# A change to a kernel

A Trainium2 kernel in raw Bass. Each change is traced through the code before it is run; then its result is given, and at the end why.

## The inputs

From the reference program:

~~~python
D_MODEL = 1024
BATCH = 1
SEQ = 512
DEPTH = 2
GRID_W = 64
CTX_LEN = 256
HEAD_DIM = 64
ROPE_BASE = 10000.0
EPS = 1e-6
NEG_INF = -1e30
ATTN_SCALE = HEAD_DIM ** -0.5
Q_BLOCK = 128
CHUNK = 128
A_GROUPS = 4
A_GROUP_DIM = 128
A_WIDTH = A_GROUPS * A_GROUP_DIM
B_HEADS = 4
B_QK_WIDTH = 2 * B_HEADS * HEAD_DIM
B_V_DIM = 2 * HEAD_DIM
B_V_WIDTH = B_HEADS * B_V_DIM
KV_START = 2 * A_WIDTH + B_QK_WIDTH
EVEN_IN = 2 * A_WIDTH + 2 * B_QK_WIDTH + B_V_WIDTH
EVEN_OUT = A_WIDTH + B_V_WIDTH
C_HEADS = 16
C_KV_HEADS = 4
C_GROUP = C_HEADS // C_KV_HEADS
WINDOW = 128
C_Q_WIDTH = C_HEADS * HEAD_DIM
C_KV_WIDTH = C_KV_HEADS * HEAD_DIM
C_IN = C_Q_WIDTH + 2 * C_KV_WIDTH
FFN_HIDDEN = ((8 * D_MODEL + 3 * 256 - 1) // (3 * 256)) * 256
N_EVEN = (DEPTH + 1) // 2
N_ODD = DEPTH // 2
ALPHA = (2 * DEPTH) ** 0.25
BETA = (8 * DEPTH) ** -0.25
LN_EPS = 1e-6
D_FF = ((math.ceil(8 * D_MODEL / 3) + 255) // 256) * 256
RWKV_HEAD = 64
D_A = 3 * D_MODEL // 4
H_A = D_A // RWKV_HEAD
def setup_inputs(seed=0):
    out = dict(first_inputs(seed))
    for name, value in second_inputs(seed + 1).items():
        if name != "x":
            out[name + "_2"] = value
    return out
def setup_inputs(seed=0):
    import zlib
    import numpy as np
    out = dict(_drawn_inputs(seed))
    spreads = {}
    factors = {'norm1_g': 8.0,
     'norm2_g': 6.718,
     'sgu_b': 3.604,
     'diff_lq1': 200.0,
     'diff_lk1': 4.423,
     'diff_lq2': 4.447,
     'diff_subln_g': 8.0,
     'odd_sink': 8.0,
     'final_g': 2.812,
     'ctx_2': 14.806,
     'ada_b_2': 5.44,
     'ev_w2_2': 8.0,
     'ev_a0_2': 8.0,
     'ev_a2_2': 6.339,
     'ev_k_k_2': 170.932,
     'ev_k_a_2': 6.936,
     'ev_r_k_2': 3.054,
     'ev_lnx_g_2': 200.0,
     'ev_lnx_b_2': 200.0,
     'ev_pool_scale_2': 37.187,
     'od_rpb_2': 64.0}
    for name, (base, spread) in spreads.items():
        noise = np.random.default_rng([zlib.crc32(name.encode()), seed]).standard_normal(out[name].shape)
        drawn = base * np.exp(spread * noise) if base else spread * noise
        out[name] = __import__('jax').numpy.asarray(drawn.astype(out[name].dtype))
    for name, factor in factors.items():
        out[name] = (out[name] * factor).astype(out[name].dtype)
    return out
~~~

## The kernel

This version passes the check below. Parts that the changes do not touch are left out, as marked.

~~~python
import math
from contextlib import ExitStack
import concourse.bass as bass
from concourse import mybir
F32 = mybir.dt.float32
F32R = mybir.dt.float32r
ALU = mybir.AluOpType
ACT = mybir.ActivationFunctionType
AX = mybir.AxisListType
P = 128
D = 1024
KC = D // P
LAT, CTX = 512, 256
TOK = LAT + CTX
HEAD = 64
# ... lines 16 to 18 left out
HALF = FC // 2
SIDE = 4
# ... lines 21 to 25 left out
LAM_INIT = 0.8 - 0.6 * math.exp(-0.3 * 0)
SCALE = HEAD ** -0.5
RC = 64
NCH = TOK // RC
# ... lines 30 to 46 left out
ROWCOL = {"lam": 0, "sink": 256, "sgu_b": 272}
NROWS = 784
class Stage:
    def __init__(self, k, name):
        self.k, self.name = k, name
# ... lines 52 to 65 left out
    def sb(self, name, shape, dtype=F32):
        return self.k.tmp.enter_context(self.k.nc.sbuf_tensor(f"{self.name}_{self.k.stage_no}_{name}", shape, dtype))
# ... lines 68 to 75 left out
class Feed:
    def __init__(self, k, plan, ring, name):
        self.plan, self.at = plan, 0
        self.ring = ring
        self.landed = [k.nc.alloc_semaphore(f"{name}_landed{s}") for s in range(RING)]
        self.used = [k.nc.alloc_semaphore(f"{name}_used{s}") for s in range(RING)]
        base = [0] * RING
        self.base = []
        for _, n, pattern in plan:
            self.base.append(list(base))
            for slot, *_ in pattern:
                base[slot] += n
# ... lines 88 to 90 left out
        before = self.base[stage][slot] + sum(1 for e in pattern[:j] if e[0] == slot)
        return slot, before, sum(1 for e in pattern if e[0] == slot)
    def issue(self, sp, stage, i, ahead=None, only=None):
        for j, (slot, src, mul, off) in enumerate(self.plan[stage][2]):
# ... lines 95 to 103 left out
            sp.dma_start(self.ring[:, slot, 0:w], t).then_inc(self.landed[slot], 16)
    def program(self, sp, side=None):
        s = self.at
        n = self.plan[s][1]
        self.issue(sp, s, 0, ahead=False)
# ... lines 109 to 120 left out
        slot, before, per = self.count(self.at, j)
# ... lines 122 to 125 left out
    def wait_done(self, eng, i, j):
        slot, before, per = self.count(self.at, j)
        eng.wait_ge(self.used[slot], per * i + before + 1)
class Split:
    def __init__(self, k, st, slots, width=KC * P):
        self.k, self.slots = k, slots
        self.high = st.sb("high", [P, slots, width], F32R)
        self.low = st.sb("low", [P, slots, width], F32R)
        self.products, self.high_ready = st.sem("products"), st.sem("high_ready")
    def start(self, pe):
        pe.sem_inc(self.products, self.slots)
    def entry(self, i, j, base):
        return len(self.k.feed.plan[self.k.feed.at][2]) * i + base + j
    def write_high(self, act, i, j, base=0):
        feed = self.k.feed
        slot, before, per = feed.count(feed.at, j)
        w = feed.plan[feed.at][2][j][1].shape[2]
        act.wait_ge(feed.landed[slot], 16 * per * i + 16 * (before + 1))
        act.wait_ge(self.products, self.entry(i, j, base) + 1)
        act.activation(self.high[:, j % self.slots, 0:w], feed.ring[:, slot, 0:w], ACT.Copy).then_inc(self.high_ready, 1)
    def write_low(self, pool, i, j, base=0):
        feed = self.k.feed
        slot, before, per = feed.count(feed.at, j)
        w = feed.plan[feed.at][2][j][1].shape[2]
        pool.wait_ge(self.high_ready, self.entry(i, j, base) + 1)
        pool.tensor_tensor(self.low[:, j % self.slots, 0:w], feed.ring[:, slot, 0:w],
                           self.high[:, j % self.slots, 0:w].bitcast(F32), ALU.subtract).then_inc(feed.used[slot], 1)
    def wait(self, pe, i, j):
        feed = self.k.feed
        slot, before, per = feed.count(feed.at, j)
        pe.wait_ge(feed.used[slot], per * i + before + 1)
        return j % self.slots
    def wait_done(self, eng, i, j, base=0):
        eng.wait_ge(self.products, self.entry(i, j, base) + 1 + self.slots)
    def products_of(self, pe, dst, weights, values, first=True, last=True):
# ... lines 161 to 164 left out
class ModulationProducts:
    def __init__(self, k, st, names):
        self.k, self.names = k, names
        self.vec = st.sb("mod_vec", [P, KC, 32])
        self.pick4, self.pick = st.sb("mod_pick4", [P, 4, 2]), st.sb("mod_pick", [P, 2])
        self.zeroed, self.vec_ready = st.sem("mod_zeroed"), st.sem("mod_vec_ready")
        self.pick_landed, self.pick_ready = st.sem("mod_pick_landed"), st.sem("mod_pick_ready")
    def load(self, sp):
        picked = self.k.io["ident"].rearrange("p (q r) -> p q r", q=4)[:, :, 0:2]
        sp.dma_start(self.pick4[:, :, :], picked).then_inc(self.pick_landed, 16)
    def scalar(self, act):
        act.wait_ge(self.zeroed, 1)
        for s, name in enumerate(self.names):
            ins = act.activation(self.vec[:, :, s], col(self.k, name, 0, KC), ACT.Silu)
        ins.then_inc(self.vec_ready, 1)
    def vector(self, dve):
        dve.memset(self.vec[:, :, :], 0.0).then_inc(self.zeroed, 1)
        dve.wait_ge(self.pick_landed, 16)
        for q in (0, 2):
            dve.tensor_tensor(self.pick4[:, q, :], self.pick4[:, q, :], self.pick4[:, q + 1, :], ALU.add)
        dve.drain()
        dve.tensor_tensor(self.pick[:, :], self.pick4[:, 0, :], self.pick4[:, 2, :], ALU.add).then_inc(self.pick_ready, 1)
    def product(self, pe, acc, c, weights):
        q = c % 4
        return pe.matmul(acc[32 * q:32 * q + 32, :], self.vec[:, c, :], weights, start=c < 4, stop=c >= 4)
# ... lines 190 to 209 stand in the diff
            side.done(mm, j)
    def copy(self, dve, i, group):
        self.k.side.wait_done(dve, i, 3)
# ... lines 213 to 218 stand in the diff
            pe.wait_ge(self.products.pick_ready, 1)
# ... lines 220 to 230 stand in the diff
    pass
def program(nc, io, out):
    k = K()
    k.nc = nc
    k.io = io
    k.stage_no = 0
    with ExitStack() as ctx:
        def sb(name, shape):
            return ctx.enter_context(nc.sbuf_tensor(name, shape, F32))
        k.h = sb("h", [P, KC, TOK])
        k.ring = sb("ring", [P, RING, SLOT])
        k.small = sb("small", [P, NSMALL])
        k.mod, k.mod_next = sb("mod_even", [P, 6 * KC, 2]), sb("mod_odd", [P, 6 * KC, 2])
        k.ones = sb("ones", [P, P])
        k.eps = sb("eps", [P, 2])
        k.ps = ctx.enter_context(nc.psum_tensor("ps", [P, 8, 512], F32))
# ... lines 247 to 254 left out
        k.feed = Feed(k, weight_plan(io), k.ring, "weights")
        k.side = Feed(k, side_plan(io), None, "side")
        first = max(s.num for s in k.side.used) + 1
        k.sem_pools = [range(first, first + 58), range(first + 58, first + 116)]
        k.padded = nc.dram_tensor("padded_bias", (16 * DR, PADW), F32).ap()
        k.saved_h = nc.dram_tensor("saved_h", (P, KC, TOK), F32).ap()
# ... lines 261 to 267 stand in the diff
            project_in(k, "diff_in", DIFF_WORK, 5, TOK, rope=True)
        with ExitStack() as k.tmp:
            diff_attention(k)
        project_out(k, TOK, 2, True)
        with channel_mixer(k):
            feed_forward(k, TOK, 5, True, lambda st: rms_stream(k, st, TOK, "ffn", 0), ("c", "cc"), col(k, "ada_b", 48, 48))
# ... lines 274 to 304 left out
class mixer:
    def __init__(self, k, split, mo_tokens, qkv=None, lora=False):
        self.k, self.split, self.mo_tokens, self.qkv, self.lora = k, split, mo_tokens, qkv, lora
    def __enter__(self):
# ... lines 309 to 317 left out
        if self.lora:
            wide = lambda name: k.mo_stack.enter_context(k.nc.sbuf_tensor(f"{name}{k.stage_no}", [P, 2, TOK], F32R))
            k.lora = (wide("lora_high"), wide("lora_low"), k.mo_stack.enter_context(k.nc.sbuf_tensor(f"lora_gate{k.stage_no}", [P, TOK], F32)))
# ... lines 321 to 325 left out
class channel_mixer(mixer):
    def __init__(self, k):
        self.k = k
# ... lines 329 to 342 left out
                  [("v", [20, 21, 22, 23], 4)] + NEIGHBOUR_FEATURES[11:16])
LORA_ORDER = (3, 4, 0, 1, 2)
# ... lines 345 to 351 stand in the diff
        return [part for h in range(2) for part in (
# ... lines 353 to 356 left out
    return [
        ada(io["ada0"]),
# ... lines 359 to 366 left out
        ("neighbour", 1, [(j % RING, nw, 0, tile) for j, tile in enumerate(entry_tiles(NEIGHBOUR_WORK))]),
# ... lines 368 to 374 stand in the diff
    a = COL[name][0] + at
    return k.small[:, a:a + n]
def region(k, r, n=TOK):
    return k.psf[:, 1024 * r:1024 * r + n]
def load_inputs(k):
    with Stage(k, "load") as st:
# ... lines 381 to 391 left out
def store(k, out):
    with Stage(k, "store") as st:
        @st.block.sync
# ... lines 395 to 408 stand in the diff
        @st.block.sync
        def _(sp):
            products.load(sp)
# ... lines 412 to 423 left out
        def _(pe):
            def turn(g):
                pe.wait_ge(rows_copied, g + 1)
                for n in range(4):
                    mm = products.turn(pe, outs, 8 * g + 2 * n, rows[:, g % 2, :], n)
                mm.then_inc(turned, 1)
            pe.wait_ge(products.vec_ready, 1)
            for g in range(GROUPS):
                if g >= 2:
                    pe.wait_ge(rows_copied, g - 1)
                for j in range(RING):
                    slot = feed.wait(pe, g, j)
                    for c_ in range(KC):
                        mm = products.product(pe, acc[:, g % 2, j * P:(j + 1) * P], c_, k.ring[:, slot, c_ * P:(c_ + 1) * P])
                    feed.done(mm, j)
                if g == 1:
# ... lines 440 to 448 stand in the diff
        def _(dve):
            products.vector(dve)
            for g in range(GROUPS):
                feed.wait_done(dve, g, RING - 1)
# ... lines 453 to 465 stand in the diff
                 zeros[0:120, 0:PADW].unsqueeze(1).to_broadcast([120, 2, PADW])).then_inc(k.bias_sem, 16)
# ... lines 467 to 479 left out
        mm = pe.matmul(k.ps[32 * i:32 * i + 32, bank, 0:q], k.ones[:, 0:32], values[:, q * i:q * (i + 1)], start=first, stop=last)
    return mm
class StreamSums:
    def __init__(self, k, st, tokens, bank, updated, base, squares=None):
        self.k, self.tokens, self.bank, self.updated, self.base, self.sq = k, tokens, bank, updated, base, squares
        self.squared, self.summed = st.sem("stream_squared"), st.sem("stream_summed")
    def scalar(self, act, c):
        act.wait_ge(self.updated, self.base + c + 1)
        if c >= len(self.sq):
            act.wait_ge(self.summed, c - len(self.sq) + 1)
        act.activation(self.sq[c % len(self.sq)], self.k.h[:, c, 0:self.tokens], ACT.Square).then_inc(self.squared, 1)
    def tensor(self, pe, c):
        if self.sq:
            pe.wait_ge(self.squared, c + 1)
            values = self.sq[c % len(self.sq)]
        else:
            pe.wait_ge(self.updated, self.base + c + 1)
            values = self.k.h[:, c, 0:self.tokens]
        quarter_sums(self.k, pe, self.bank, values, self.tokens // 4, c == 0, c == KC - 1).then_inc(self.summed, 1)
class TokenSums:
    def __init__(self, k, st, tokens):
        self.k, self.n, self.q = k, tokens, tokens // 4
        self.pick, self.picks_ready = st.sb("pick", [P, 4, P], F32R), st.sem("picks_ready")
        self.factor = st.sb("factor", [P, self.q])
        self.high, self.low = st.sb("factor_high", [P, self.q], F32R), st.sb("factor_low", [P, self.q], F32R)
    def build(self, act):
        act.activation(self.pick[:, :, :], self.k.ones[:, :].unsqueeze(1).to_broadcast([P, 4, P]), ACT.Copy, scale=0.0)
        act.drain()
        for i in range(4):
            rows = slice(32 * i, 32 * i + 32)
# ... lines 510 to 531 left out
class NormedStream:
    def __init__(self, k, st, tokens, scale_at, shift_at, gain, offset=None, kept=False, context=False, by_columns=False,
# ... lines 534 to 538 left out
        self.sums = None if rooted else TokenSums(k, st, self.normed)
        self.sq = st.sb("norm_sq", [P, 4, TOK]) if squares is None else squares
        self.gains, self.shifts = st.sb("norm_gains", [P, KC, 2]), st.sb("norm_shifts", [P, KC, 2])
        self.bank, self.root = bank, region(k, r, self.normed)
# ... lines 543 to 556 left out
    def load(self, sp):
        if self.context:
            sp.dma_start(self.k.h[:, :, LAT:TOK], self.k.io["ctx2"]).then_inc(self.landed, 16)
# ... lines 560 to 566 left out
    def gpsimd(self, pool, only=None):
        k, n = self.k, self.tokens
        for c in self.by_pool if only is None else (only,):
            pool.wait_ge(self.high_ready, c + 1)
            pool.tensor_tensor(k.hn[1][:, c, 0:n], self.sq[:, c % 4, 0:n], k.hn[0][:, c, 0:n].bitcast(F32),
                               ALU.subtract).then_inc(self.low_pool, 1)
    def tensor(self, pe):
        n = self.normed
        if self.offset is not None:
            pe.wait_ge(self.mean_split, 1)
            self.sums.spread(pe, self.root).then_inc(self.mean_spread, 1)
            for c in range(KC):
                pe.wait_ge(self.squared, c + 1)
                self.sums.add(pe, self.bank, self.sq[:, c % 4, 0:n], c == 0, c == KC - 1).then_inc(self.summed, 1)
        pe.wait_ge(self.split_ready, 1)
        self.sums.spread(pe, self.root).then_inc(self.spread, 1)
# ... lines 583 to 589 left out
    def scalar(self, act):
        if self.offset is not None:
            self.sums.build(act)
            self.squares(act)
        self.roots(act)
        if self.offset is None:
            self.sums.build(act)
# ... lines 597 to 599 left out
    def high(self, act, chunks=range(KC)):
        k = self.k
        for c in chunks:
# ... lines 603 to 605 left out
            for a, b, s in spans(self.tokens):
# ... lines 607 to 609 left out
                if self.by_columns and a == 0:
                    grid, groups = dst.rearrange("p (j r c) -> p j r c", r=8, c=8), by_groups(src)
# ... lines 612 to 646 left out
        n, sums = self.normed, self.sums
# ... lines 648 to 652 left out
    def vector(self, dve, weights=None):
        if self.offset is not None:
            self.centre(dve)
            dve.wait_ge(self.summed, KC)
        if self.rooted:
            self.prepare(dve)
        else:
            self.factor(dve, self.prepare)
        if weights:
            weights()
        self.apply(dve)
    def factor(self, dve, meanwhile=None):
        sums = self.sums
# ... lines 666 to 752 left out
        sums = TokenSums(k, st, tokens)
# ... lines 754 to 799 left out
def tile_products(k, pe, i, j, dst, src, tokens, split=None, chunks=range(KC), first=True, last=True):
# ... lines 801 to 827 left out
        mm = split.products_of(pe, dst, (src[0][:, c, ts], src[1][:, c, ts]),
                               (split.high[:, slots, cols], split.low[:, slots, cols]), c == 0, c == KC - 1)
# ... lines 830 to 837 left out
        sums = StreamSums(k, st, tokens, 6, updated, 0, [sq[:, 0, :], sq[:, 1, :]] if squares else None)
# ... lines 839 to 911 left out
def feed_forward(k, tokens, gate_at, squares, stream, next_c=None, next_bias=None):
    feed, side = k.feed, k.side
    FIRST, UP, DOWN = 2, 4 * (HALF // 2), 8
    with ExitStack() as k.tmp, Stage(k, "feed") as st:
# ... lines 916 to 924 left out
        if next_c:
            side.ring = st.sb("side_ring", [P, SIDE, KC * P])
            sm = SideModulation(k, st, next_c)
        sums = StreamSums(k, st, tokens, 4, y_free, 10, [gate] if squares else None)
# ... lines 929 to 962 left out
        def _(pe):
            split.start(pe)
            for h in range(2):
# ... lines 966 to 1002 left out
                mm.then_inc(split.products, 1)
# ... lines 1004 to 1012 left out
        def _(act):
            act.sem_inc(gated, 1)
            for h in range(2):
                (first, e), (up, e1), (down, e2) = sections(h)
                def store_high(n):
                    act.wait_ge(multiplied, n + (HALF * h + 2))
                    act.activation(hid[0][:, bass.ds(n, 1), :].rearrange("p a t -> p (a t)"), whole,
                                   ACT.Copy).then_inc(hid_high_ready, 1)
# ... lines 1021 to 1054 left out
        def _(dve):
            dve.sem_inc(multiplied, 1)
            dve.sem_inc(y_free, 2)
            for h in range(2):
                (first, e), (up, e1), (down, e2) = sections(h)
                def chunk(i, p, n, eb):
# ... lines 1061 to 1065 left out
                    dve.tensor_tensor(hid[1][:, bass.ds(n, 1), :].rearrange("p a t -> p (a t)"), whole, high,
                                      ALU.subtract).then_inc(hid_low_ready, 1)
# ... lines 1068 to 1090 left out
                else:
                    for n in range(DOWN):
# ... lines 1093 to 1099 stand in the diff
            side.at = side_base + 4
    if next_c:
        k.mod, k.mod_next = k.mod_next, k.mod
def constants(k, st, *names):
    return [st.sb(n, list(k.io[n].shape)) for n in names]
def project_in(k, name, work, slots, q_tokens, rope=False, more=None, stream=None):
    feed = k.feed
    T = TOK // P
    entries, at = [], 0
# ... lines 1109 to 1113 left out
    with ExitStack() as k.tmp, Stage(k, name) as st:
# ... lines 1115 to 1117 left out
        if rope:
            rot, cos, sin = constants(k, st, "rot", "cos", "sin")
            tmp = st.sb("rope_tmp", [P, LAT])
            landed, turned, roped = st.sem("constants_landed"), st.sem("turned"), st.sem("roped")
# ... lines 1122 to 1144 left out
        def _(pe):
            def turn(f):
                if f == 0:
                    pe.wait_ge(landed, 48)
                pe.wait_ge(feature_copied, f + 1)
                if f >= 2:
                    pe.wait_ge(roped, f - 1)
                dst, _, _ = place(features[f])
                pe.matmul(turned_bank(f), rot[:, :], dst[:, 0:LAT], start=True, stop=True).then_inc(turned, 1)
# ... lines 1154 to 1158 left out
            for n, (kind, tiles, _) in enumerate(work):
                if kind == "v":
# ... lines 1161 to 1163 left out
                    for t in range(T):
# ... lines 1165 to 1170 left out
                        else:
                            mm.then_inc(split.products, len(tiles))
# ... lines 1173 to 1185 left out
        def _(act):
# ... lines 1187 to 1196 left out
            groups = 0
            for n, (kind, tiles, first) in enumerate(work):
                last = entries[n] + len(tiles) - 1
                if kind == "v":
                    if norm and norm.kept and not groups:
                        act.wait_ge(norm.keep_done, 1)
                    for t in range(T):
                        if t < T - 1:
                            act.wait_ge(values_done, groups * (T - 1) + t + 1)
                        else:
                            split.wait_done(act, 0, last)
                        bank = 4 + (groups * T + t) % 2
                        act.activation(k.v[:, t, P * first:P * (first + len(tiles))], k.ps[:, bank, 0:P * len(tiles)],
                                       ACT.Copy).then_inc(values_copied, 1)
                    groups += 1
                    refill(n)
                else:
# ... lines 1214 to 1219 left out
                    act.activation(dst[:, 0:tokens], src, ACT.Copy, scale=scale).then_inc(feature_copied, 1)
# ... lines 1221 to 1240 left out
class PairAttention:
    def __init__(self, k, st, steps, width, lead):
        self.k, self.steps, self.lead = k, steps, lead
        self.narrow = width <= 512
        self.ident, self.ident_landed = st.sb("ident", [P, P]), st.sem("ident_landed")
        self.scores = st.sb("scores", [P, 2, lead + width])
        self.probs = st.sb("probs", [P, 2, 2, lead + width])
        self.turned = st.sb("turned", [P, 2, 2, P * max(len(step["blocks"]) for step in steps)])
        self.least = st.sb("least", [P, 2, 2])
        self.negmax = st.sb("negmax", [P, 2, 2])
        self.sums = st.sb("sums", [P, 2, 2])
# ... lines 1252 to 1256 left out
        self.values_done, self.out_read = st.sem("values_done"), st.sem("out_read")
    def load(self, sp):
        sp.dma_start(self.ident[:, :], self.k.io["ident"]).then_inc(self.ident_landed, 16)
# ... lines 1260 to 1266 left out
    def tensor(self, pe):
        k, steps = self.k, self.steps
        before = 2 if self.narrow else 1
        def scores(n):
# ... lines 1271 to 1273 left out
            for at, (a, b, key) in enumerate(step["parts"]):
                for s in range(2):
                    rows = slice(64 * s, 64 * s + 64)
# ... lines 1277 to 1279 left out
        def turn(n, s):
            pe.wait_ge(self.probs_ready[s], n + 1)
            if self.narrow and n:
                pe.wait_ge(self.turned_ready, 2 * (n - 1) + s + 1)
            elif not self.narrow and (n or s):
                pe.wait_ge(self.turned_ready, 2 * n + s)
            for b, at in enumerate(steps[n]["blocks"]):
                block = self.probs[:, n % 2, s, self.lead + at:self.lead + at + P]
                mm = pe.transpose(self.turn_area(n, s)[:, b * P:(b + 1) * P], block, self.ident[:, :])
            mm.then_inc(self.turn_done, 1)
# ... lines 1290 to 1325 left out
    def weigh(self, dve, n):
        for s in range(2):
            dve.wait_ge(self.exp_done, 2 * n + s + 1)
            dve.reciprocal(self.recip[:, n % 2, s:s + 1], self.sums[:, n % 2, s:s + 1]).then_inc(self.recip_ready, 1)
        dve.drain()
        probs = self.probs[:, n % 2, 0, self.lead:self.lead + self.steps[n]["n"]]
        dve.tensor_scalar(probs, probs, self.recip[:, n % 2, 0:1], None, ALU.mult).then_inc(self.probs_ready[0], 1)
# ... lines 1333 to 1336 left out
    def scalar(self, act):
# ... lines 1338 to 1345 left out
        def copy(n, s):
# ... lines 1347 to 1350 left out
            act.activation(self.turned[:, n % 2, s, 0:P * len(steps[n]["blocks"])], area, ACT.Copy).then_inc(self.turned_ready, 1)
# ... lines 1352 to 1360 left out
    def put_out(self, dve, pair, by_columns=False):
        dve.wait_ge(self.values_done, 4 * pair + 4)
        dst, src = self.k.mo[:, pair, :], self.out(pair)
        if by_columns:
            dst, src = by_groups(dst), src.rearrange("p (j r c) -> p j r c", r=8, c=8)
        dve.tensor_copy(dst, src).then_inc(self.out_read, 1)
def gating_mlp(k):
    nc, feed = k.nc, k.feed
    T, G = TOK // P, 4
    with Stage(k, "gating") as st:
# ... lines 1371 to 1374 left out
        rows = st.sb("rows", [P, NROWS])
# ... lines 1376 to 1385 left out
        def _(sp):
            sp.dma_start(wst[:, :, :], k.io["sgu_wt"]).then_inc(landed, 16)
            sp.dma_start(rows[:, :], k.io["rows"].partition_broadcast(P)).then_inc(landed, 16)
# ... lines 1389 to 1400 left out
        def _(pe):
# ... lines 1402 to 1405 left out
            def mix(g):
                pe.wait_ge(normed, g + 1)
                if g >= 2:
                    pe.wait_ge(done, g - 1)
                for t in range(T):
                    mm = pe.matmul(region(k, MIX_REGION[g])[:, t * P:(t + 1) * P], v[:, t, g * P:(g + 1) * P], wst[:, g, :],
                                   start=True, stop=True)
                mm.then_inc(mixed, 1)
# ... lines 1414 to 1421 left out
            pe.sem_inc(split.products, 4)
# ... lines 1423 to 1431 left out
        def _(act):
# ... lines 1433 to 1451 left out
            act.activation(rstd[:, :, :], mv[:, :, :, 1], ACT.Sqrt, bias=k.eps[:, 0:1]).then_inc(root_ready, 1)
# ... lines 1453 to 1455 left out
        def _(dve):
# ... lines 1457 to 1468 left out
            for g in range(G):
                for t in range(T):
                    part = v[:, t, g * P:(g + 1) * P]
# ... lines 1472 to 1474 left out
            for g in range(G):
                dve.wait_ge(mixed, g + 1)
                bias = rows[:, ROWCOL["sgu_b"] + g * P:ROWCOL["sgu_b"] + (g + 1) * P]
                mo = k.mo[:, g, :]
                dve.tensor_tensor(mo.rearrange("p (t c) -> p t c", t=T), region(k, MIX_REGION[g]).rearrange("p (t c) -> p t c", t=T),
                                  bias.unsqueeze(1).to_broadcast([P, T, P]), ALU.add)
# ... lines 1481 to 1483 left out
    feed.at += 1
# ... lines 1485 to 1491 stand in the diff
        junk = st.sb("junk", [P, HEAD])
# ... lines 1493 to 1495 left out
        turned = st.sb("turned", [P, 2, TOK])
        negmax = st.sb("negmax", [P, 2, 2])
        sums, ratio = st.sb("sums", [P, 2, N]), st.sb("ratio", [P, 2, 2])
        o, osq = st.sb("o", [P, N, P]), st.sb("osq", [P, T, P])
        squares, scale = st.sb("squares", [P, N]), st.sb("scale", [P, N])
        dots_ready, lam_exp, lam_ready = st.sem("dots_ready"), st.sem("lam_exp"), st.sem("lam_ready")
        scores_done, max_ready, exp_done = st.sem("scores_done"), st.sem("max_ready"), st.sem("exp_done")
        mixed_ready, turn_done, turned_ready = st.sem("mixed_ready"), st.sem("turn_done"), st.sem("turned_ready")
# ... lines 1504 to 1509 stand in the diff
                keys = [(0, 512), (512, 768)] if t < LAT // P else [(512, 768)]
                units.append(dict(h=h, t=t, keys=keys, off=keys[0][0], n=TOK - keys[0][0]))
        @st.block.sync
# ... lines 1513 to 1518 stand in the diff
            for h in range(H):
                pool.wait_ge(out_read, T * (h + 1))
                if h:
                    pool.wait_ge(squares_read, h)
                part = o[:, T * h:T * (h + 1), :]
                pool.tensor_tensor(osq[:, :, :], part, part, ALU.mult).then_inc(squared, 1)
        @st.block.tensor
        def _(pe):
            def scores(n):
                u = units[n]
                if n > 0:
                    pe.wait_ge(max_ready, 2 * n)
                for at, (a, b) in enumerate(u["keys"]):
                    for s in range(2):
                        half = slice(64 * s, 64 * s + 64)
                        mm = pe.matmul(region(k, s)[:, a - u["off"]:b - u["off"]], k.q[half, u["h"], u["t"] * P:(u["t"] + 1) * P],
# ... lines 1535 to 1537 left out
            def turn(n):
                pe.wait_ge(mixed_ready, n + 1)
                if n:
                    pe.wait_ge(turned_ready, n)
                for b in range(units[n]["n"] // P):
                    cols = slice(b * P, (b + 1) * P)
                    mm = pe.transpose(region(k, 2)[:, cols], mixed[:, n % 2, cols], ident[:, :])
                mm.then_inc(turn_done, 1)
            def values(n):
                u = units[n]
                pe.wait_ge(turned_ready, n + 1)
                if n >= 2:
# ... lines 1550 to 1567 stand in the diff
                    pe.wait_ge(head_read, h - 1)
                for t in range(T):
# ... lines 1570 to 1572 left out
        def _(act):
            def exps(n):
# ... lines 1575 to 1577 left out
                for s in range(2):
                    act.wait_ge(max_ready, 2 * n + s + 1)
                    act.activation(probs[:, n % 2, s, 0:u["n"]], scores_out[:, s, 0:u["n"]], ACT.Exp, bias=negmax[:, n % 2, s:s + 1], scale=-1.0,
                                   accum_out=sums[:, s, n:n + 1]).then_inc(exp_done, 1)
            def copy(n):
                act.wait_ge(turn_done, n + 1)
# ... lines 1584 to 1596 stand in the diff
                act.wait_ge(head_turned, h + 1)
                act.activation(k.mo[:, 4 + h, :], region(k, h % 2), ACT.Copy, scale=gain[:, :]).then_inc(head_read, 1)
        @st.block.vector
        def _(dve):
            def maxima(n):
                u = units[n]
                for s in range(2):
                    dve.wait_ge(scores_done, 2 * n + s + 1)
                    if n:
                        dve.wait_ge(exp_done, 2 * n + s - 1)
                    dve.tensor_tensor_reduce(scores_out[:, s, 0:u["n"]], region(k, s, u["n"]), none[:, 0:u["n"]], -1.0, HUGE,
                                             ALU.add, ALU.min, negmax[:, n % 2, s:s + 1]).then_inc(max_ready, 1)
            def weigh(n):
                m = n % 2
                dve.wait_ge(exp_done, 2 * n + 2)
                dve.reciprocal(ratio[:, m, 0:1], sums[:, 1, n:n + 1])
                dve.drain()
                dve.scalar_tensor_tensor(out=ratio[:, m, 1:2], in0=sums[:, 0, n:n + 1], scalar=ratio[:, m, 0:1], in1=lam[:, :],
                                         op0=ALU.mult, op1=ALU.mult)
                dve.drain()
            def mix(n):
                u, m = units[n], n % 2
                if n >= 2:
                    dve.wait_ge(turn_done, n - 1)
                dve.scalar_tensor_tensor(out=mixed[:, m, 0:u["n"]], in0=probs[:, m, 1, 0:u["n"]], scalar=ratio[:, m, 1:2],
# ... lines 1622 to 1648 stand in the diff
                    add_squares(n // T - 1)
# ... lines 1650 to 1655 stand in the diff
            dve.scalar_tensor_tensor(out=scale[:, :], in0=squares[:, :], scalar=1.0 / P, in1=scale[:, :],
                                     op0=ALU.mult, op1=ALU.add).then_inc(scale_ready, 1)
            dve.wait_ge(root_ready, 1)
            dve.reciprocal(scale[:, :], scale[:, :])
            dve.drain()
            for h in range(H):
# ... lines 1662 to 1667 stand in the diff
        rows, sinks = st.sb("rows", [P, NROWS]), st.sb("sinks", [P, 16])
        landed = st.sem("constants_landed")
# ... lines 1670 to 1687 left out
        N = len(steps)
# ... lines 1689 to 1692 left out
        def _(sp):
            sp.dma_start(mask[:, :], k.io["window_mask"]).then_inc(landed, 16)
            sp.dma_start(rows[:, :], k.io["rows"].partition_broadcast(P)).then_inc(landed, 16)
# ... lines 1696 to 1730 left out
def load_column_mask(k, sp):
    for kind, g in MASK_BLOCKS:
        a, b = max(16 * g - 8, 0), min(16 * g + 24, GRID_W)
        at = a - (16 * g - 8)
        for half in range(2):
            for r in range(8):
                row, rows = 64 * half + 8 * r, 16 * g + 8 * half
                sp.dma_start(k.column_mask[row:row + 8, kind, at:at + b - a],
                             k.io["column_mask"][rows:rows + 8, a:b]).then_inc(k.mask_sem, 16)
def neighbourhood_attention(k):
    LEFT = {0: [(128, 256), (64, 128)], 1: [(128, 384)], 2: [(256, 512)], 3: [(384, 512), (0, 64)]}
    AT, WIDTH = (256, 0, 0, 448), (192, 256, 256, 192)
    with Stage(k, "neighbour") as st:
        bias, raw_bias = st.sb("bias", [P, 2, 2, 640]), st.sb("raw_bias", [P, 2, 256])
# ... lines 1745 to 1763 left out
        N = len(steps)
# ... lines 1765 to 1842 left out
def lora_and_pooling(k):
    feed = k.feed
    wide_high, wide_low, gate = k.lora
    with Stage(k, "lora") as st:
# ... lines 1847 to 1860 left out
        zeroed, copied, mixed, landed, pooled_ready, products = (st.sem("zeroed"), st.sem("copied"), st.sem("mixed"),
# ... lines 1862 to 1963 left out
class HeadSums:
    def __init__(self, k, st):
        self.k = k
        self.bones, self.pick = st.sb("bones", [P, P]), st.sb("pick", [P, 4, P])
        self.zeroed, self.landed = st.sem("pick_zeroed"), st.sem("bones_landed")
    def clear(self, pool):
        pool.memset(self.pick[:, :, :], 0.0).then_inc(self.zeroed, 1)
    def load(self, sp):
        sp.dma_start(self.bones[:, :], self.k.io["bones"]).then_inc(self.landed, 16)
        sp.wait_ge(self.zeroed, 1)
        for q in range(4):
            for h in range(2):
                sp.dma_start(self.pick[32 * q + 16 * h:32 * q + 16 * h + 16, q, :],
                             self.k.io["bones"][64 * h:64 * h + 16, :]).then_inc(self.landed, 16)
# ... lines 1978 to 1993 left out
def rwkv_in(k):
# ... lines 1995 to 1997 left out
    with Stage(k, "rwkv_in") as st:
        split = Split(k, st, 4)
        sums = HeadSums(k, st)
        raw = st.sb("raw", [P, 3, RAWW])
        mix, unit = st.sb("mix", [P, 2, 3, TOK]), st.sb("unit", [P, 2, TOK])
# ... lines 2003 to 2114 left out
def rwkv_pairs(k):
# ... lines 2116 to 2124 left out
    with Stage(k, "rwkv") as st:
        sums = HeadSums(k, st)
# ... lines 2127 to 2146 left out
        turned, vt = st.sb("turned", [P, 2, NCH, 2, RC]), st.sb("vt", [P, 2, NCH, RC])
# ... lines 2148 to 2150 left out
        sm, sf = st.sb("sm", [P, 2, 2, HEAD]), st.sb("sf", [P, 2, HEAD])
        zs, sa = st.sb("zs", [P, 2, HEAD]), st.sb("sa", [P, 2, HEAD])
        t1, root = st.sb("t1", [P, TOK]), st.sb("root", [P, QT])
        S = {n: st.sem(n) for n in (
            "constants", "own_ready", "wa_landed", "landed", "val_even", "val_odd", "prep_done",
            "decay_done", "decay_ready", "decay_free", "a_done", "a_ready", "lin_ready", "cum_ready", "exp_ready", "op_done",
            "v_turned", "v_copied", "l_done", "lt_ready", "turn_done", "turn_copied",
            "ct_ready", "xd_first", "g_done", "g_copied", "u_done", "x_ready", "join_even", "join_odd",
            "state_ready", "z_done", "z_copied", "sa_done", "sa_copied", "ds_done", "y_done",
# ... lines 2160 to 2646 left out
        def _(dve):
# ... lines 2648 to 2679 left out
            def key_sums(j):
                both = kds[:, j % 3, :]
# ... lines 2682 to 2722 left out
            def advance(i):
# ... lines 2724 to 2761 left out
                if inverting:
                    inverse(i, 4, 2)
                    inverse(i, 4, 3)
                    for d in range(2):
                        dve.memset(sm[:, d, 0, :], 0.0).then_inc(S["state_ready"], 1)
# ... lines 2767 to 2775 left out
            def finish(j, part):
                if part == 0:
                    query(j, 1)
                    receptance(j, 1)
                if part == 1:
                    updates(j, 1)
                if part == 2:
                    key_sums(j)
# ... lines 2784 to 2829 left out
def _tiles(w, kc=KC):
    w = w.reshape(kc, P, -1, P)
    return w.transpose(2, 1, 0, 3).reshape(-1, P, kc * P)
def _features(v):
    return v.reshape(-1, P).T
def _constants(np):
# ... lines 2836 to 2865 left out
    for g, win in enumerate((2, 4, 8, 16)):
        for a, n in ((0, LAT), (LAT, CTX)):
            tt = np.arange(n)
            inv[64 * (g % 2):64 * (g % 2) + 64, g // 2, a:a + n] = 1.0 / (np.clip(tt + win // 2, 0, n) - np.clip(tt - win // 2, 0, n))
    c["pool_inv"] = inv
    return {n: np.ascontiguousarray(a, dtype=np.float32) for n, a in c.items()}
def _layout(np, x):
    a = _constants(np)
    both = np.concatenate([x["x"][0], x["ctx"][0]], 0)
    a["h0"] = both.T.reshape(KC, P, TOK).transpose(1, 0, 2)
# ... lines 2876 to 2882 stand in the diff
            a[f"ffn_d{n}"] = w.reshape(2, HALF, P, KC, P).transpose(0, 3, 2, 1, 4).reshape(2 * KC, P, HALF * P)
    a["even_in"], a["even_out"] = _tiles(x["even_w_in"][0]), _tiles(x["even_w_out"][0])
    w = x["odd_w_qkv"][0]
    order = [8 * c + 4 * s + j for c in range(2) for j in range(4) for s in range(2)]
    wq = w[:, :1024].reshape(D, 16, HEAD)[:, order].reshape(D, 1024)
    a["odd_in"] = _tiles(np.concatenate([wq, w[:, 1024:]], 1))
    a["odd_out"] = _tiles(x["odd_w_out"][0].reshape(16, HEAD, D)[order].reshape(1024, D))
# ... lines 2890 to 2915 left out
    io = {n: nc.dram_tensor(f"in_{n}", v.shape, F32, kind="ExternalInput").ap() for n, v in arrays.items()}
# ... lines 2917 to 2921 left out
~~~

## The check

Each version is built for the chip and then run in the instruction-level simulator with its race detector on. The run must end, and the outputs must be finite and agree with the reference within bounds. A version can fail by a data race, a semaphore race, a deadlock, NaN or inf, wrong values, a read of memory that it has not written, or a refusal by the build. The simulator fills memory that was never written with NaN and refuses most reads of bytes that still belong to an earlier tile.

## Change 1, to the kernel above

~~~diff
--- before.py
+++ after.py
@@ -190,20 +190,19 @@
     def turn(self, pe, bank, at, rows, n):
         return pe.matmul(bank[:, bass.ds(at, 2)], rows[:, n * P:(n + 1) * P], self.pick[:, :], start=True, stop=True)
 class SideModulation:
-    GROUPS = 6 * D // 512
-    def __init__(self, k, st, names):
-        self.k = k
+    def __init__(self, k, st, names, groups=6 * D // 512, at=0):
+        self.k, self.groups = k, groups
         self.products = ModulationProducts(k, st, names)
         self.rows = st.sb("side_rows", [P, 512])
         self.rows_copied, self.turned = st.sem("side_rows_copied"), st.sem("side_turned")
-        self.bank, self.acc = k.ps[:, 6, 0:2 * 48], k.ps[:, 7, :]
-    def accumulate(self, pe, i, group):
+        self.bank, self.acc = k.ps[:, 6, at:at + 8 * groups], k.ps[:, 7, :]
+    def accumulate(self, pe, i, group, slots=range(SIDE)):
         side = self.k.side
         if isinstance(group, int) and group == 0:
             pe.wait_ge(self.products.vec_ready, 1)
         else:
             pe.wait_ge(self.rows_copied, group)
-        for j in range(4):
+        for j in slots:
             slot = side.wait(pe, i, j)
             for b in range(2):
                 mm = self.products.product(pe, self.acc, 2 * j + b, side.ring[:, slot, 512 * b:512 * b + 512])
@@ -213,6 +212,11 @@
         if not (isinstance(group, int) and group == 0):
             dve.wait_ge(self.turned, group)
         dve.tensor_copy(self.rows[:, :], self.acc).then_inc(self.rows_copied, 1)
+    def copy_by_scalar(self, act, group):
+        self.k.side.wait_done(act, group, SIDE - 1)
+        if group:
+            act.wait_ge(self.turned, group)
+        act.activation(self.rows[:, :], self.acc, ACT.Copy).then_inc(self.rows_copied, 1)
     def turn(self, pe, group):
         pe.wait_ge(self.rows_copied, group + 1)
         if isinstance(group, int) and group == 0:
@@ -220,11 +224,11 @@
         for n in range(4):
             mm = self.products.turn(pe, self.bank, 8 * group + 2 * n, self.rows, n)
         mm.then_inc(self.turned, 1)
-    def finish(self, dve, bias):
-        dve.wait_ge(self.turned, self.GROUPS)
+    def finish(self, dve, dst, bias):
+        dve.wait_ge(self.turned, self.groups)
         both = self.bank.rearrange("p (n s) -> p n s", s=2)
         for s in range(2):
-            dve.tensor_tensor(self.k.mod_next[:, :, s], both[:, :, s], bias, ALU.add)
+            dve.tensor_tensor(dst[:, :, s], both[:, :, s], bias, ALU.add)
 def spans(tokens):
     return [(0, LAT, 0), (LAT, TOK, 1)] if tokens == TOK else [(0, LAT, 0)]
 class K:
@@ -261,7 +265,7 @@
         k.mixed_pairs = nc.dram_tensor("mixed_pairs", (PAIRS, 4, P, TOK), F32).ap()
         k.bias_table = nc.dram_tensor("bias_table", (16, 2, 8, 8, 8, 32), F32).ap()
         load_inputs(k)
-        modulation(k, "c", "cc", "ada_b", 0)
+        modulation(k, "c", "cc", "ada_b")
         with mixer(k, True, TOK, (4, TOK, 4, 512)):
             with ExitStack() as k.tmp:
                 gating_mlp(k)
@@ -345,7 +349,7 @@
 RWKV_TILES = [6 * kind + i for i in range(PAIRS) for kind in (1, 0, 2)]
 def weight_plan(io):
     def ada(w):
-        return ("modulation", 12, [(s, w, 4, s) for s in range(4)])
+        return ("modulation", 4, [(s, w, 4, s) for s in range(4)])
     def out(w):
         return ("project_out", 2, [(s, w, 4, s) for s in range(4)])
     def ffn(g, u, d):
@@ -368,7 +372,8 @@
         out(io["od_out"]), *ffn(io["ffn_g3"], io["ffn_u3"], io["ffn_d3"]),
     ]
 def side_plan(io):
-    return [part for w in ("ada1", "ada2", "ada3") for h in range(2) for part in (
+    late = ("late", 8, [(s, io["ada0"], 4, 16 + s) for s in range(SIDE)])
+    return [late] + [part for w in ("ada1", "ada2", "ada3") for h in range(2) for part in (
         ("first", 1, [(s % SIDE, io[w], 0, 24 * h + s) for s in range(4)]),
         ("up", HALF // 2, [(s % SIDE, io[w], 4, 24 * h + 4 + s) for s in range(4)]))]
 def col(k, name, at=0, n=1):
@@ -395,14 +400,14 @@
         def _(sp):
             sp.dma_start(out, k.h[:, :, 0:LAT]).then_inc(k.out_sem, 16)
             sp.wait_ge(k.out_sem, 16)
-def modulation(k, c, cc, bias, layer):
+def modulation(k, c, cc, bias):
     feed = k.feed
-    GROUPS = 12
+    GROUPS = 4
     with ExitStack() as k.tmp, Stage(k, "modulation") as st:
         products = ModulationProducts(k, st, (c, cc))
         rows = st.sb("rows", [P, 2, 512])
         rows_copied, turned, group_read = st.sem("rows_copied"), st.sem("turned"), st.sem("group_read")
-        acc, outs = k.ps[:, 0:2, :], k.ps[:, 2, 0:2 * 48]
+        acc, outs = k.ps[:, 0:2, :], k.ps[:, 2, 0:8 * GROUPS]
         norm = rms_stream(k, st, TOK, "mixer", 0, bank=5, r=3)
         loaded = st.sem("stream_loaded")
         sums = StreamSums(k, st, TOK, 5, loaded, 0, [norm.sq[:, c, :] for c in range(4)])
@@ -440,9 +445,10 @@
                     pe.wait_ge(products.pick_ready, 1)
                 if g > 0:
                     turn(g - 1)
-                if g < KC:
-                    sums.tensor(pe, g)
-                elif g == KC + 1:
+                if g < 2:
+                    for c_ in range(4 * g, 4 * g + 4):
+                        sums.tensor(pe, c_)
+                elif g == 2:
                     norm.tensor(pe)
             turn(GROUPS - 1)
         @st.block.vector
@@ -453,13 +459,13 @@
                 if g >= 2:
                     dve.wait_ge(turned, g - 1)
                 dve.tensor_copy(rows[:, g % 2, :], acc[:, g % 2, :]).then_inc(rows_copied, 1)
-                if g == KC:
+                if g == 1:
                     dve.wait_ge(sums.summed, KC)
                     norm.factor(dve)
             dve.wait_ge(turned, GROUPS)
             both = outs.rearrange("p (n s) -> p n s", s=2)
             for s in range(2):
-                dve.tensor_tensor(k.mod[:, :, s], both[:, :, s], col(k, bias, layer * 48, 48), ALU.add)
+                dve.tensor_tensor(k.mod[:, 0:4 * GROUPS, s], both[:, :, s], col(k, bias, 0, 4 * GROUPS), ALU.add)
     feed.at += 1
 def pad_bias(k, sp, zeros):
     sp.dma_start(k.padded.rearrange("(p r) c -> p r c", p=120),
@@ -1093,7 +1099,7 @@
                         split.wait_done(dve, n // 4, n % 4, e2)
                         residual(k, dve, tokens, gate_at, n, n % 2).then_inc(y_free, 1)
             if next_c:
-                sm.finish(dve, next_bias)
+                sm.finish(dve, k.mod_next, next_bias)
             feed.at, side.at = base, side_base
         feed.at = base + 6
         if next_c:
@@ -1485,7 +1491,11 @@
 def diff_attention(k):
     H, T = 4, TOK // P
     N = H * T
+    FIRST = 2 * KC
     with Stage(k, "diff") as st:
+        side = k.side
+        side.ring = st.sb("side_ring", [P, SIDE, KC * P])
+        sm = SideModulation(k, st, ("c", "cc"), (6 * KC - FIRST) // 4, 2 * P)
         ident, ident_landed = st.sb("ident", [P, P]), st.sem("ident_landed")
         rows, rows_landed = st.sb("rows", [P, NROWS]), st.sem("rows_landed")
         dots, lam, gain = st.sb("dots", [P, 2]), st.sb("lam", [P, 1]), st.sb("gain", [P, 1])
@@ -1504,6 +1514,7 @@
         values_done, out_read, squared = st.sem("values_done"), st.sem("out_read"), st.sem("squared")
         squares_read, scale_ready, root_ready = st.sem("squares_read"), st.sem("scale_ready"), st.sem("root_ready")
         scaled, head_turned, head_read = st.sem("scaled"), st.sem("head_turned"), st.sem("head_read")
+        out_area = lambda n: k.ps[:, 6, P * (n % 2):P * (n % 2) + P]
         units = []
         for h in range(H):
             for t in range(T):
@@ -1513,6 +1524,9 @@
         def _(sp):
             sp.dma_start(rows[:, :], k.io["rows"].partition_broadcast(P)).then_inc(rows_landed, 16)
             sp.dma_start(ident[:, :], k.io["ident"]).then_inc(ident_landed, 16)
+            sm.products.load(sp)
+            for g in range(sm.groups):
+                side.issue(sp, side.at, g)
         @st.block.gpsimd
         def _(pool):
             st.clear_last(pool)
@@ -1550,18 +1564,25 @@
                     pe.wait_ge(out_read, n - 1)
                 tiles = range(u["off"] // P, T)
                 for b, tile in enumerate(tiles):
-                    mm = pe.matmul(k.ps[:, 6 + n % 2, 0:P], turned[:, n % 2, b * P:(b + 1) * P],
+                    mm = pe.matmul(out_area(n), turned[:, n % 2, b * P:(b + 1) * P],
                                    k.v[:, tile, u["h"] * P:(u["h"] + 1) * P], start=b == 0, stop=b == len(tiles) - 1)
                 mm.then_inc(values_done, 1)
-            pe.wait_ge(ident_landed, 16)
             scores(0)
             for n in range(N + 2):
                 if n + 1 < N:
                     scores(n + 1)
+                if n == 1:
+                    pe.wait_ge(ident_landed, 16)
                 if 1 <= n <= N:
                     turn(n - 1)
                 if n >= 2:
                     values(n - 2)
+                if n == 4:
+                    pe.wait_ge(sm.products.pick_ready, 1)
+                if n >= 4 and n % 3 == 1:
+                    sm.turn(pe, (n - 4) // 3)
+                if 1 <= n < N and n % 3:
+                    sm.accumulate(pe, n // 3, n // 3, range(0, 2) if n % 3 == 1 else range(2, SIDE))
             for h in range(H):
                 pe.wait_ge(scaled, h + 1)
                 if h >= 2:
@@ -1584,13 +1605,17 @@
                 if n >= 2:
                     act.wait_ge(values_done, n - 1)
                 act.activation(turned[:, n % 2, 0:units[n]["n"]], region(k, 2, units[n]["n"]), ACT.Copy).then_inc(turned_ready, 1)
-            act.wait_ge(dots_ready, 1)
-            act.activation(dots[:, :], dots[:, :], ACT.Exp).then_inc(lam_exp, 1)
+            sm.products.scalar(act)
             for n in range(N + 1):
                 if n < N:
                     exps(n)
+                if n == 0:
+                    act.wait_ge(dots_ready, 1)
+                    act.activation(dots[:, :], dots[:, :], ACT.Exp).then_inc(lam_exp, 1)
                 if n:
                     copy(n - 1)
+                if n and n % 3 == 0:
+                    sm.copy_by_scalar(act, n // 3 - 1)
             act.wait_ge(scale_ready, 1)
             act.activation(scale[:, :], scale[:, :], ACT.Sqrt).then_inc(root_ready, 1)
             for h in range(H):
@@ -1622,27 +1647,29 @@
                                          in1=probs[:, m, 0, 0:u["n"]], op0=ALU.mult, op1=ALU.add).then_inc(mixed_ready, 1)
             def put_out(n):
                 dve.wait_ge(values_done, n + 1)
-                dve.tensor_copy(o[:, n, :], k.ps[:, 6 + n % 2, 0:P]).then_inc(out_read, 1)
+                dve.tensor_copy(o[:, n, :], out_area(n)).then_inc(out_read, 1)
             def add_squares(h):
                 dve.wait_ge(squared, h + 1)
                 dve.tensor_reduce(squares[:, T * h:T * (h + 1)], osq[:, :, :], AX.X, ALU.add).then_inc(squares_read, 1)
             dve.memset(none[:, :], 0.0)
+            sm.products.vector(dve)
+            maxima(0)
             dve.wait_ge(rows_landed, 16)
             for j in range(2):
                 dve.tensor_tensor_reduce(junk[:, :], rows[:, 128 * j:128 * j + 64], rows[:, 128 * j + 64:128 * j + 128],
                                          1.0, 0.0, ALU.mult, ALU.add, dots[:, j:j + 1])
                 dve.drain()
             dve.tensor_scalar(gain[:, :], col(k, "subln"), 1.0 - LAM_INIT, None, ALU.mult).then_inc(dots_ready, 1)
-            dve.wait_ge(lam_exp, 1)
-            dve.scalar_tensor_tensor(out=lam[:, :], in0=dots[:, 1:2], scalar=LAM_INIT, in1=dots[:, 0:1],
-                                     op0=ALU.subtract, op1=ALU.subtract)
-            dve.drain()
-            for n in range(N + 1):
+            for n in range(1, N + 1):
                 if n < N:
                     maxima(n)
-                if n:
-                    weigh(n - 1)
-                    mix(n - 1)
+                if n == 1:
+                    dve.wait_ge(lam_exp, 1)
+                    dve.scalar_tensor_tensor(out=lam[:, :], in0=dots[:, 1:2], scalar=LAM_INIT, in1=dots[:, 0:1],
+                                             op0=ALU.subtract, op1=ALU.subtract)
+                    dve.drain()
+                weigh(n - 1)
+                mix(n - 1)
                 if n >= 3:
                     put_out(n - 3)
                 if n >= T + 4 and n % T == 4:
@@ -1650,6 +1677,7 @@
             put_out(N - 2)
             put_out(N - 1)
             add_squares(H - 1)
+            sm.finish(dve, k.mod[:, FIRST:6 * KC, :], col(k, "ada_b", FIRST, 6 * KC - FIRST))
             dve.drain()
             dve.scalar_tensor_tensor(out=scale[:, :], in0=sums[:, 0, :], scalar=EPS, in1=sums[:, 0, :], op0=ALU.mult, op1=ALU.mult)
             dve.drain()
@@ -1662,6 +1690,7 @@
                 part = o[:, T * h:T * (h + 1), :]
                 dve.tensor_tensor(part, part, scale[:, T * h:T * (h + 1)].unsqueeze(2).to_broadcast([P, T, P]),
                                   ALU.mult).then_inc(scaled, 1)
+    side.at += 1
 def window_attention(k):
     with Stage(k, "window") as st:
         mask, = constants(k, st, "window_mask")
@@ -2876,7 +2905,8 @@
     a["ctx2"] = x["ctx_2"][0].T.reshape(KC, P, CTX).transpose(1, 0, 2)
     for l in range(2):
         for n, w in ((l, x["ada_w"][l]), (2 + l, x["ada_w_2"][l])):
-            a[f"ada{n}"] = w.reshape(4, 2, P, 12, 512).transpose(3, 0, 2, 1, 4).reshape(48, P, 1024) if n else _tiles(w)
+            groups = w.reshape(4, 2, P, 12, 512).transpose(3, 0, 2, 1, 4).reshape(48, P, 1024)
+            a[f"ada{n}"] = groups if n else np.concatenate([_tiles(w[:, :2 * D]), groups[16:]])
         a[f"ffn_g{l}"], a[f"ffn_u{l}"] = _tiles(x["ffn_w_in"][l][:, :FF]), _tiles(x["ffn_w_in"][l][:, FF:])
         a[f"ffn_g{2 + l}"], a[f"ffn_u{2 + l}"] = _tiles(x["ffn_w1_2"][l]), _tiles(x["ffn_w3_2"][l])
         for n, w in ((l, x["ffn_w_out"][l]), (2 + l, x["ffn_w2_2"][l])):
~~~

### Trace

1. Hunks in order.
- `SideModulation`: `groups`, `at`, `slots`; `self.bank = k.ps[:, 6, at:at + 8 * groups]`, `acc` stays bank 7.
- New `copy_by_scalar`: ScalarE copies bank 7 to `rows`, increments `rows_copied`.
- `finish` takes `dst`.
- `program`, `weight_plan`: `modulation` has 4 groups; `ada` trips 12 to 4.
- `side_plan`: new first stage `late`, 8 trips, tiles `4*i + 16 + s` of `ada0`.
- `modulation`: `outs` is bank 2, columns 0:32; `sums.tensor` and `norm.tensor` move earlier; only `k.mod[:, 0:16]` is written.
- `feed_forward`: passes `k.mod_next`.
- `diff_attention`: `side_ring` (16 KiB a partition), `sm` with 8 groups at column 256; `out_area(n)` puts both output buffers in bank 6; `sm.turn`, `sm.accumulate`, `sm.copy_by_scalar`, `sm.finish` are woven in; `ident_landed`, `dots`, `lam` waits move; `side.at += 1`.
- `_layout`: `ada0` is 16 tiles plus 32 grouped tiles.

2. Counts. H = 4, T = 6, N = 24, FIRST = 16, groups = (48 − 16)//4 = 8. `sm.bank` is bank 6, columns 256:320. `late` reads tiles 16..47 of 48; `groups[16:]` starts at column group 4, that is column 2048 = 2·D. The layout agrees.

3. `modulation`. PE at g = 0 issues `sums.tensor` for c = 0..3, at g = 1 for c = 4..7, at g = 2 `norm.tensor`. DVE at g = 1 waits `summed` ≥ 8 and runs `factor`. PE at g = 1 does `turn(0)` (needs `rows_copied` ≥ 1), then the sums; at g = 2 it needs `rows_copied` ≥ 1, `turn(1)` needs 2, which DVE gives before its `summed` wait. `norm.tensor` waits `split_ready` from `factor`. No cycle in the printed lines; the ScalarE half of this stage is left out. `k.mod[:, 16:48]` is now written only in `diff_attention`; `project_out(k, TOK, 2, True)`, the call with index 2, comes after it. The reads in `gating_mlp` and `project_in` are left out.

4. Side groups in `diff_attention`. `accumulate` runs at n = 1, 2 (group 0), 4, 5 (group 1), up to 22, 23 (group 7). `turn` runs at n = 4, 7, ..., 25, groups 0..7; the loop reaches n = 25. ScalarE copies at n = 3, 6, ..., 24, groups 0..7. Bank 7: the copy of group g waits for the `used` count of slot 3; the next `accumulate` waits `rows_copied` ≥ g + 1. `rows`: the copy waits `turned` ≥ g, `turn` waits `rows_copied` ≥ g + 1. Bank 7 and `rows` are ordered both ways. Splitting the slots keeps c = 0..3 with `start` and c = 4..7 without; no other matmul writes bank 7 between, since `values` has left it.

5. Cycle? PE at n = 4 waits for the copy at ScalarE n = 3, after `exps(3)` and `copy(2)`. `exps(3)` needs `maxima(3)`, thus `scores(3)` (PE n = 2). `copy(2)` needs `turn(2)` (PE n = 3) and `values_done` ≥ 1 (PE n = 2). All earlier on PE. At start DVE memsets `vec`, waits for DMAs and `scores(0)`; ScalarE `exps(0)`, then `dots_ready`; DVE at n = 1 waits `lam_exp`, which ScalarE gives right after `exps(0)`. No deadlock.

6. Bank 6, `values` against `put_out`. Before, `values(n)` wrote bank `6 + n % 2`, and `pe.wait_ge(out_read, n - 1)` guarded the same buffer. Now `values(n)` writes bank 6 at columns 0:128 or 128:256 over all 128 partitions. The Trainium skill, "PSUM — Partial Sum Buffer", states that a TensorE write and a VectorE read on one bank and quadrant collide even on disjoint columns, so the guard must be by bank. The question: is `put_out(m − 1)` ordered with `values(m)`?
- `put_out(m − 1)` waits `values_done` ≥ m only.
- `values(m)` waits `turned_ready` ≥ m + 1 and `out_read` ≥ m − 1, which covers `put_out(m − 2)` only.

7. By hand, m = 1. DVE order: n = 3 is `maxima(3)`, `weigh(2)`, `mix(2)`, `put_out(0)`. PE order: n = 3 is `scores(4)`, `turn(2)`, `values(1)`. `scores(4)` waits `max_ready` ≥ 8, from `maxima(3)`. `turn(2)` waits `mixed_ready` ≥ 3, from `mix(2)`. `values(1)` has no `out_read` wait (n < 2) and waits `turned_ready` ≥ 2. The last DVE instruction it depends on is `mix(2)`, issued before `put_out(0)`. So `values(1)` need not follow `put_out(0)`. The reverse: `put_out(0)` waits `values_done` ≥ 1, met by `values(0)` at PE n = 2. Neither orders the pair. After `mix(2)` completes, DVE copies columns 0:128 of bank 6 while PE runs six transposes and then writes columns 128:256 of bank 6.

8. Middle and last. m = 12: PE n = 14 waits `mixed_ready` ≥ 14 (`mix(13)`, DVE n = 14) and `out_read` ≥ 11 (`put_out(10)`, DVE n = 13); `put_out(11)` follows `mix(13)` and is unguarded against `values(12)`. m = 23: `values(23)` waits `out_read` ≥ 22, while `put_out(22)` waits `values_done` ≥ 23 only. The unordered pair recurs on every unit. The byte ranges are disjoint, so values survive if the two miss in time, but nothing enforces that.

9. `sm.turn` also writes bank 6. At PE n = 4 it follows `values(2)`, which waits `out_read` ≥ 1; `put_out(1)` is issued at DVE n = 4 after `mix(3)` and is ordered with neither. The same bank conflict, a second source.

10. Written-bits in bank 6. Each `values` group issues its matmuls back to back, `start=b == 0`; `turn` uses `start=True, stop=True`. A later `start` clears bits, not data, and no group is open across another. The sums are right.

11. `sm.finish` waits `turned` ≥ 8 and follows `put_out(23)`, so PE writes to bank 6 are done; the later head transposes use `region(k, h % 2)`, banks 0..3. One PSUM input, one SBUF input: legal. `ident_landed` is now awaited at n = 1, ahead of `turn(0)`; `scores` shows no use of `ident`. `lam` is written before `weigh(0)` with a drain.

12. Space and semaphores. SBUF grows by about 19.1 KiB in this stage; the total cannot be formed. Seven semaphores are added to a pool of 58; about 19 are visible already, so about 26. The ring-reuse waits of `issue` are left out.

13. Weighing. No deadlock or wrong count appears. The missing order between the TensorE writes and VectorE reads of bank 6 holds on every schedule, first at `values(1)` against `put_out(0)`. The doubt is whether the detector judges by bank rather than by bytes; the check lists bank conflicts as races. The forecast is a data race on bank 6.

Verdict before the run: it fails with a data race (chance of passing: 30 in 100).

### Result

The version failed with a data race.

~~~text
PsumBankConflict: PSUM bank conflict (core 0): PE WRITE(ps) and the earlier DVE READ(ps) both use PSUM bank 6, partitions 0-31, and nothing orders them: the earlier instruction is DVE instruction #189 and engine PE is only synchronized with DVE instructions through #188.
Prior Instruction I-2874 : DVE TensorCopy wait:S[diff_5_values_done]>=1 out=[dt.float32@diff_5_o_set:[[3072, 128], [1, 128]]] in=[dt.float32@ps_set+3072:[[4096, 128], [1, 128]]]  update:S[diff_5_out_read]++1
Current Instruction I-2049 :  PE Matmult wait:S[diff_5_turned_ready]>=2 out=[dt.float32@ps_set+3200:[[4096, 128], [1, 128]]] in=[dt.float32@v2_set:[[3072, 128], [1, 128]], dt.float32@diff_5_turned_set+768:[[1536, 128], [1, 128]]] start_tensor_calc=True stop_tensor_calc=False tile_size=(128, 128) tile_position=(0, 0) 
~~~

## Trying a fix

Steps 6 and 7 found this: DVE #189 is `put_out(0)`, reading `ps_set+3072`; the PE write at `ps_set+3200` is `values(1)`, waiting only `turned_ready` ≥ 2. The same slip at `sm.turn`, step 9, needs its own `out_read` wait.

~~~diff
--- before.py
+++ after.py
@@ -1561,6 +1561,6 @@
                 u = units[n]
                 pe.wait_ge(turned_ready, n + 1)
-                if n >= 2:
-                    pe.wait_ge(out_read, n - 1)
+                if n:
+                    pe.wait_ge(out_read, n)
                 tiles = range(u["off"] // P, T)
                 for b, tile in enumerate(tiles):
@@ -1581,4 +1581,5 @@
                     pe.wait_ge(sm.products.pick_ready, 1)
                 if n >= 4 and n % 3 == 1:
+                    pe.wait_ge(out_read, n - 1)
                     sm.turn(pe, (n - 4) // 3)
                 if 1 <= n < N and n % 3:
~~~

`values(n)` now follows `put_out(n - 1)`, and `sm.turn` at PE n follows `put_out(n - 2)`. The strictest wait, `out_read` ≥ 3 at n = 4, needs DVE n = 5, whose inputs are `scores(5)`, `exps(4)`, `turn(2)` and `values(2)`, all issued earlier; at n = 25 the count is 24, the last `put_out`. No cycle appears, and no space or semaphore is added. The left-out waits of `issue`, and later faults hidden so far, remain the risk. Chance of passing: 85 in 100.

The patched version passed the check.

The run confirms that the two waits suffice in the simulator; it was not run on a chip. The patch cures the fault: each bank 6 write now follows the earlier reads there. At a unit with `sm.turn`, PE gives up overlap with `put_out(n - 2)`. With `sm.turn` moved ahead of `values(n - 2)`, `out_read` ≥ n − 2 would do by the same count; that was not run. The wait before `sm.turn` was not tested alone.

## Why change 1 failed

The rule comes from the Trainium skill, "PSUM — Partial Sum Buffer": two engines that use one bank and quadrant at the same time collide even on disjoint columns. In the starting kernel `6 + n % 2` alternated banks, so `pe.wait_ge(out_read, n - 1)` covered the last reader of the same bank. On a chip an overlap in time gives an error status and mostly wrong reads; whether these two would overlap was not tried.

The trace in hindsight. Steps 6 and 7 decided it and named the reported pair.

Step 12 miscounts: "Seven semaphores are added" is six (four in `ModulationProducts`, plus `rows_copied` and `turned`); with the 20 printed before, the total of 26 stands. Step 8's "recurs on every unit" holds for m = 1..23; `values(0)` has no earlier `put_out`.

The result settles the doubt of step 13: for accesses to PSUM by two different engines, the detector judges by bank and quadrant, not by bytes. Step 13's "the check lists bank conflicts as races" is not in the printed check, which names data races but no bank conflicts; only the result shows that a bank conflict counts as one.

The conflict of step 9 follows from the code, but the first run stopped before it. That step names `put_out(1)` alone; `put_out(2)`, which waits only for `values(2)`, was unordered with the same `sm.turn`, and the patched version's wait at n = 4 covers both. Step 11 inferred the banks of the head transposes from the ScalarE read, the PE lines being left out; steps 3 and 12 left unprinted waits unchecked.

To carry over. When a change packs two PSUM buffers that alternated banks into columns of one bank, check that any two accesses by different engines to one bank and quadrant, reads and writes alike, are ordered, not only those to the same columns. Here the wait of `n - 1`, enough for two banks, became `n`.
